# A change to a kernel

A Trainium2 kernel in raw Bass. Each change is traced through the code before it is run; then its result is given, and at the end why.

## The inputs

From the reference program:

~~~python
D_MODEL = 2048
BATCH = 1
SEQ = 256
DEPTH = 1
CHUNK = 64
Q_BLOCK = 128
MIX_WIDTH = D_MODEL
DIFF_HEADS = 4
DIFF_QK_DIM = 128
DIFF_V_DIM = 2 * DIFF_QK_DIM
DIFF_WIDTH = DIFF_HEADS * DIFF_V_DIM
GMLP_CHUNK = 128
GMLP_GROUPS = 8
GMLP_GROUP_DIM = 128
GMLP_WIDTH = GMLP_GROUPS * GMLP_GROUP_DIM
IN_DIM = 3 * DIFF_HEADS * 2 * DIFF_QK_DIM // 2 * 2 // 2 * 1 + 0
IN_DIM = 2 * (DIFF_HEADS * 2 * DIFF_QK_DIM) + DIFF_WIDTH + 2 * GMLP_WIDTH
NUM_BUCKETS = 32
MAX_DISTANCE = 128
FFN_HIDDEN = ((8 * D_MODEL // 3 + 255) // 256) * 256
PLE_DIM = 256
EPS = 1e-6
NEG_INF = -1e30
N_META = 16
POOL_WIDTH = D_MODEL
POOL_WINDOWS = (2, 4, 8, 16)
N_POOL_GROUPS = len(POOL_WINDOWS)
POOL_GROUP = POOL_WIDTH // N_POOL_GROUPS
CONV_WIDTH = D_MODEL
CONV_K = 3
N_BRANCHES = 2
FFN_HIDDEN_2 = ((8 * D_MODEL // 3 + 255) // 256) * 256
IN_PROJ_WIDTH = POOL_WIDTH + 3 * CONV_WIDTH + N_BRANCHES * D_MODEL
_drawn_inputs = setup_inputs
def setup_inputs(seed=0):
    out = dict(first_inputs(seed))
    for name, value in second_inputs(seed + 1).items():
        if name != "x":
            out[name + "_2"] = value
    return out
def setup_inputs(seed=0):
    import zlib
    import numpy as np
    out = dict(_drawn_inputs(seed))
    spreads = {}
    factors = {'lambda_k1': 2.957,
     'lambda_q2': 2.884,
     'gmlp_ln_b': 7.168,
     'norm_mix_g_2': 2.977,
     'b_gate_2': 8.0,
     'pool_scale_2': 30.933,
     'norm_ffn_g_2': 14.984,
     'norm_final_g_2': 7.719}
    for name, (base, spread) in spreads.items():
        noise = np.random.default_rng([zlib.crc32(name.encode()), seed]).standard_normal(out[name].shape)
        drawn = base * np.exp(spread * noise) if base else spread * noise
        out[name] = __import__('jax').numpy.asarray(drawn.astype(out[name].dtype))
    for name, factor in factors.items():
        out[name] = (out[name] * factor).astype(out[name].dtype)
    return out
~~~

## The kernel

This version passes the check below. Parts that the changes do not touch are left out, as marked.

~~~python
import math
from contextlib import ExitStack
import numpy as np
import concourse.bass as bass
from concourse import mybir
ALU = mybir.AluOpType
ACT = mybir.ActivationFunctionType
AXX = mybir.AxisListType.X
F32 = mybir.dt.float32
F32R = mybir.dt.float32r
P = 128
D = 2048
T = 256
META = 16
TM = META + T
KT = D // P
GC = 512
MT = GC // P
HID = 5632
HEADS = 4
# ... lines 21 to 25 left out
LINE = 512
# ... lines 27 to 29 left out
RAWS = 4
RING = 4
AHEAD = 3
V1 = {"attn": 0, "ffn": 16, "fin": 32, "mix2": 48, "ffn2": 64, "subln": 80}
# ... lines 34 to 36 left out
    def __init__(self, name, turns, kinds, pieces, reads, loads, peel=0):
        self.name, self.turns, self.kinds, self.pieces = name, turns, kinds, pieces
        self.reads = reads
        self.loads = loads
        self.peel = peel
        self.per_turn = pieces * len(kinds)
def schedule():
# ... lines 44 to 64 left out
    add("cout", 2, ["cout"] * 2, 8, ("A", "halves", n), pair("conv_out_w_2", 0))
    n += 4
    add("wo", 2, ["res_ffn2"] * 2, 8, ("B", "halves", n), pair("w_o_2", 0))
    n += 4
    ffn(add, "f2", n + 4, ("w_gate_up_2", 0), ("w_gate_up_2", HID), "w_down_2", ["tpart", "tpart", "tlast"], "token")
    g = p = 0
    for x in s:
        x.g0, x.p0 = g, p
        g += x.turns * len(x.kinds)
        p += x.turns * x.per_turn
    return s, p
def ffn(add, name, n, gate, up, down, kinds, layout):
    src = n - 4
    for c, groups in enumerate((4, 4, 3)):
        first = 4 * GC * c
        add(f"{name}_up{c}", groups, ["gate", "up"], 8, ("A", "halves", src),
            [(gate[0], 0, gate[1] + first, GC), (up[0], 0, up[1] + first, GC)], peel=0 if c else 1)
        add(f"{name}_down{c}", 2, [kinds[c]] * 2, 2 * groups, ("B", layout, n),
            [(down, first, 0, 2 * GC), (down, first, GC, 2 * GC)], peel=2 if c == 2 else 0)
        n += groups
    return n + 4 if kinds[2] == "res_gate" else n
PER = {
    "res_ffn": (2, 1, 2, 1, 1), "part": (1, 0, 0, 0, 1), "gate": (0, 1, 1, 0, 1), "up": (1, 1, 1, 1, 1),
    "plgate": (5, 2, 4, 1, 1), "ga": (0, 1, 1, 0, 1), "gbr": (0, 1, 1, 0, 1), "cv": (0, 0, 0, 0, 0),
# ... lines 89 to 99 stand in the diff
}
for _head in range(HEADS):
    for _step, _at in (("scores", 0), ("turn", 3), ("pv", 4), ("head_norm", 5)):
        _n = 1 + 5 * _head + _at
        SIDE.setdefault(("g", _n) if _n < 16 else ("u", _n - 16), []).append((_step, _head))
class Tally:
    def __init__(self, sem):
        self.sem, self.n, self.turn, self.per = sem, 0, None, 0
    def mark(self, ins):
        ins.then_inc(self.sem, 1)
        self.n += 1
    def skip(self, k=1):
# ... lines 112 to 120 stand in the diff
    if left == 1:
        run(whole, whole)
    elif left > 1:
        start = {i: t.n for i, t in tallies.items()}
        with eng.Fori(whole, seg.turns) as turn:
            for i, t in tallies.items():
                t.turn, t.per, t.n = turn, per[i], start[i] - whole * per[i]
            run(turn, None)
        for i, t in tallies.items():
            moved = t.n - (start[i] - whole * per[i])
            assert moved == per[i], (seg.name, seg.kinds, i, moved, per[i])
            t.turn, t.n = None, start[i] + left * per[i]
def bass_two_blocks(nc, ins, out):
    SEGS, TOTAL = schedule()
    with ExitStack() as ctx:
        def sem(name):
            return ctx.enter_context(nc.semaphore(name))
        def sb(name, shape, dt=F32):
            return ctx.enter_context(nc.sbuf_tensor(name, shape, dt))
        def overlay(**shapes):
            with ExitStack() as own:
                return [own.enter_context(nc.sbuf_tensor(n, s[0], s[1])) if isinstance(s, tuple) else
                        own.enter_context(nc.sbuf_tensor(n, s, F32)) for n, s in shapes.items()]
        raw = sb("raw", [P, RAWS, 4, GC])
        hi = sb("hi", [P, RING, 2, GC], F32R)
        lo = sb("lo", [P, RING, 2, GC], F32R)
        A = sb("A", [P, KT, 2 * T], F32R)
        line, _, = overlay(line=[P, HEADS, LINE], pad_line=[P, 1])
        _, ln_rows = overlay(pad_ln=[P, 4 * 2 * TM], ln_rows=[P, 2, 1024])
        _, qk = overlay(pad_qk=[P, 8 * 2 * TM], qk=[P, 16, T])
        _, xtok = overlay(pad_x=[P, 8 * 2 * TM], xtok=[P, 2, D])
        B = sb("B", [P, KT, 2 * TM], F32R)
# ... lines 153 to 167 left out
        V, U, Gt, bias, wsT, bs_row, probs, probsT, o_head = overlay(
            V=[P, 2, 1024], U=[P, 8, T], Gt=[P, 2, 1024], bias=[P, HEADS, T], wsT=[P, 8, P], bs_row=[P, 8, P],
            probs=[P, 2, 3 * P], probsT=[P, 3 * P], o_head=[P, 2, T])
        _, relb_in, meta_in, vin1, vin2, relb, onehot, lamv, rb = overlay(
            v_skip=[P, 2048 - 8], relb_in=[32, HEADS], meta_in=[META, D], vin1=[V1N, P], vin2=[V2N, P], relb=[32, HEADS, P],
# ... lines 173 to 181 left out
        skew = nc.dram_tensor("skewed_lines", [HEADS, P, LINE + 1], F32, kind="Internal").ap()
        raw_landed = [sem(f"raw_landed{i}") for i in range(RAWS)]
        hi_ready, lo_ready, pieces_used = sem("hi_ready"), sem("lo_ready"), sem("pieces_used")
        copied = sem("second_accumulators_copied")
        psum_free = sem("psum_free")
        act_ready = sem("act_ready")
# ... lines 188 to 195 stand in the diff
        block = ctx.enter_context(nc.Block())
        def gain(name, k):
            v, at = (vec1, V1[name]) if name in V1 else (vec2, V2[name])
            return v[:, bass.ds(k + at, 1)]
        def row_of(r, n):
            return r.unsqueeze(1).to_broadcast([P, n, r.shape[1]])
# ... lines 202 to 205 left out
        R = r_row[:, META:TM]
        V8 = V[:, :, :].rearrange("p a (k t) -> p (a k) t", t=T)
        o_sq = tiny[:, :, 0:T]
# ... lines 209 to 215 stand in the diff
                    return w.rearrange("g (k p) n -> p (g k) n", p=P)
                return (w[0] if len(w.shape) == 3 else w).rearrange("(k p) n -> p k n", p=P)
            for seg in SEGS:
                def run(turn, t):
                    done = 0
                    for name, row, col, step in seg.loads if seg.name != "plup" else seg.loads[::2]:
                        for q in range(max(1, seg.pieces // 2)):
                            n = turn * (seg.per_turn // 2) + seg.p0 // 2 + done
                            slot = (seg.p0 // 2 + (t or 0) * (seg.per_turn // 2) + done) % RAWS
                            done += 1
                            if not isinstance(n, int) or n >= RAWS:
                                sp.wait_ge(lo_ready, n * 2 - 2 * RAWS + 2)
                            if seg.name == "plup":
                                src = weights(name)[:, :, col:col + 2 * GC].rearrange("p k (c n) -> p c k n", c=2)
                                for c in range(2):
                                    sp.dma_start(raw[:, slot, 2 * c:2 * c + 2, :], src[:, c]).then_inc(raw_landed[slot], 8 * 2)
                            else:
                                k = row // P + 4 * q
                                sp.dma_start(raw[:, slot, :, :], weights(name)[:, k:k + 4, bass.ds(turn * step + col, GC)]
                                             ).then_inc(raw_landed[slot], 16)
                assert seg.turns == 1 or seg.peel >= seg.turns - 1 or seg.per_turn // 2 % RAWS == 0, seg.name
                turns_of(sp, seg, {}, run)
        PLUP = next(s for s in SEGS if s.name == "plup")
        def landed(n):
            extra = [sum(16 for u in range(2) if (PLUP.p0 // 2 + u) % RAWS == s) for s in range(RAWS)]
            first = PLUP.p0 // 2
            slot = n % RAWS
            return 16 * (n // RAWS + 1) + (extra[slot] if n >= first else 0)
        @block.gpsimd
        def _(pool):
            pool.memset(ident[:, :], 0.0).then_inc(consts_set, 1)
            pool.memset(ones[:, :], 1.0).then_inc(consts_set, 1)
# ... lines 248 to 258 stand in the diff
            if "cv" in seg.kinds:
# ... lines 260 to 284 stand in the diff
            asked, given, ready = Tally(to_act), Tally(to_dve), Tally(act_ready)
            own, pe_out, pe_in = Tally(s_step), Tally(pe_done), Tally(s_to_pe)
            loads_by = {"copied": 0}
            def wait(tally):
                act.wait_ge(tally.sem, tally.now())
# ... lines 290 to 302 stand in the diff
            act.dma_start(meta_in[:, :], ins["meta_tokens_2"]).then_inc(early_landed, 16)
            for j, name in enumerate(("lambda_q1", "lambda_k1", "lambda_q2", "lambda_k2")):
                act.dma_start(lamv[:, j, :], ins[name].to_broadcast([P, P])).then_inc(early_landed, 16)
            act.dma_start(p_in[:, :, :], ins["p"][0, 0].rearrange("(a p) d -> p a d", p=P)).then_inc(early_landed, 16)
            def split(n, slot):
                raw_slot = slot // 2 % RAWS
                if isinstance(n, int):
                    act.wait_ge(raw_landed[raw_slot], landed(n // 2))
                elif slot % 2 == 0 or slot < AHEAD:
                    act.wait_ge(raw_landed[raw_slot], turn_landed(n, slot))
                if not isinstance(n, int) or n >= RING:
                    act.wait_ge(pieces_used, n - RING + 1)
                act.activation(hi[:, slot % RING], raw[:, raw_slot, 2 * (slot % 2):2 * (slot % 2) + 2, :],
                               ACT.Copy).then_inc(hi_ready, 1)
            def turn_landed(n, slot):
                s = slot % (2 * RAWS)
                late = 16 * sum((PLUP.p0 // 2 + u) % RAWS == s // 2 for u in range(2)) if slot > PLUP.p0 else 0
                return (n - s) * (16 // (2 * RAWS)) + 16 + late
            def copy_second(G, end, b0):
                act.wait_ge(pieces_used, end)
                act.wait_ge(psum_free, G)
                wait(ready)
                act.activation(pb_copy[:, :, :], ps[:, b0:b0 + 4, T:2 * T], ACT.Copy).then_inc(copied, 1)
            def high_parts(buf, k, a, src, name, n=MT):
# ... lines 327 to 333 stand in the diff
                    act.wait_ge(psum_free, G + 1)
                    x = Gt[:, :, gi * GC:(gi + 1) * GC]
                    given.mark(act.activation(x, x, ACT.Gelu_apprx_tanh))
                    return
                if kind == "u":
                    act.wait_ge(psum_free, G + 1)
                    x = U[:, k:k + 4, :]
# ... lines 341 to 346 stand in the diff
                    ready.skip()
                    return
                if kind == "tlast":
                    act.wait_ge(psum_free, G + 1)
                    for a in range(2):
                        last = act.activation(pb_copy[:, 2 * a:2 * a + 2, :], HT[:, a, gi * GC:(gi + 1) * GC].rearrange(
                            "p (a b) -> p a b", a=2), ACT.Square, accum_out=small[:, 40 + 4 * a + gi:41 + 4 * a + gi])
# ... lines 354 to 365 stand in the diff
                    asked.skip()
                    wait_alone(asked)
                    given.mark(act.activation(some(A, k, 4, 0, T), some(h, k, 4, 0, T), ACT.Copy))
                    ready.skip()
                elif kind == "gate":
# ... lines 371 to 373 left out
                elif kind in ("up", "cb", "cout"):
                    asked.skip()
                    wait_alone(asked)
                    given.mark(act.activation(some(A if kind == "cb" else B, k, 4, 0, T), work[:, :, :], ACT.Copy))
                    ready.skip()
# ... lines 379 to 387 stand in the diff
                    given.mark(high_parts(B, k, META, lambda i: some(h, k + i, 1, 0, T), "mix2"))
                    ready.skip()
                elif kind in ("ga", "gbr"):
                    asked.skip()
                    wait_alone(asked)
                    for i in range(MT):
                        last = act.activation((G1 if kind == "ga" else G2)[:, bass.ds(k + i, 1), :], work[:, i:i + 1, :],
                                              ACT.Sigmoid, bias=gain("bgate", k + i + (0 if kind == "ga" else KT)))
# ... lines 396 to 404 left out
            def side(step, G):
                if step == "lines":
# ... lines 407 to 409 left out
                    pe_in.mark(act.activation(line[:, 2:4, :], ps[:, 6:8, :], ACT.Copy))
                    wait(pe_in)
# ... lines 412 to 414 left out
                elif step == "read_bias":
                    act.wait_ge(skew_written, 16)
                    src = bass.AP(tensor=skew.tensor, offset=P - 1, ap=[[LINE, P], [P * (LINE + 1), HEADS], [1, T]])
                    act.dma_start(bias[:, :, :], src).then_inc(bias_landed, 16)
                elif step == "turn_ws":
# ... lines 420 to 424 left out
                    act.dma_start(bs_row[:, :, :].rearrange("p g i -> p (g i)"),
                                  ins["gmlp_b"].rearrange("a g i -> a (g i)").to_broadcast([P, 1024])).then_inc(late_landed, 16)
                    act.dma_start(ln_rows[:, 0, :], ins["gmlp_ln_g"].to_broadcast([P, 1024])).then_inc(late_landed, 16)
                    act.dma_start(ln_rows[:, 1, :], ins["gmlp_ln_b"].to_broadcast([P, 1024])).then_inc(late_landed, 16)
# ... lines 429 to 461 left out
                elif step in ("turn_h0", "turn_h1"):
                    pe_out.skip()
                    wait(pe_out)
                    b0 = 4 * ((G + 1) % 2)
# ... lines 466 to 470 left out
                    if half:
                        act.dma_start(gfin_row[:, :], ins["norm_final_g_2"].unsqueeze(0).to_broadcast([P, D])).then_inc(late_landed, 16)
                else:
# ... lines 474 to 484 left out
                    elif name == "turn":
                        pe_out.skip()
                        wait(pe_out)
                        pe_in.mark(act.activation(probsT[:, :], ps[:, 6, 0:3 * P], ACT.Copy))
                    elif name == "pv":
# ... lines 490 to 492 left out
                        pe_in.mark(act.activation(o_sq[:, :, :], o_head[:, :, :], ACT.Square))
                    elif name == "head_norm":
# ... lines 495 to 501 left out
                        if hd % 2:
                            ready.skip()
            pe_out.skip(5)
            for c in range(4):
                asked.skip()
# ... lines 507 to 512 stand in the diff
                    own.mark(act.activation(pb_copy[:, :, :], xtok[:, a, b * 1024:(b + 1) * 1024].rearrange("p (k t) -> p k t", k=4),
                                            ACT.Square, accum_out=small[:, 2 + c:3 + c]))
# ... lines 515 to 523 left out
            walk(act, {1: asked, 2: given, 3: ready}, split, evacuate, side, last)
        @block.vector
        def _(dve):
            own, asked, given, ready = Tally(v_step), Tally(to_act), Tally(to_dve), Tally(act_ready)
            pe_out, pe_in, second = Tally(pe_done), Tally(v_to_pe), Tally(copied)
            def wait(tally):
                dve.wait_ge(tally.sem, tally.now())
            def step(ins):
                own.mark(ins)
                wait(own)
            def hand(ins):
                asked.mark(ins)
            def split(n, slot):
                dve.wait_ge(hi_ready, n + 1)
                if not isinstance(n, int) or n >= RING:
                    dve.wait_ge(pieces_used, n - RING + 1)
                dve.tensor_tensor(lo[:, slot % RING], raw[:, slot // 2 % RAWS, 2 * (slot % 2):2 * (slot % 2) + 2, :],
                                  hi[:, slot % RING], ALU.subtract).then_inc(lo_ready, 1)
            def add_halves(G, b0, to):
# ... lines 543 to 545 left out
                dve.tensor_tensor(to, ps[:, b0:b0 + 4, 0:T], pb_copy[:, :, :], ALU.add).then_inc(psum_free, 1)
                dve.wait_ge(psum_free, G + 1)
            def low_parts(buf, k, a, src, name, n=MT):
                for i in range(n):
                    last = dve.scalar_tensor_tensor(out=buf[:, bass.ds(k + i, 1), a + (T if a == 0 else TM):a + (T if a == 0 else TM) + T],
                                                    in0=src(i), scalar=gain(name, k + i), in1=buf[:, bass.ds(k + i, 1), a:a + T],
                                                    op0=ALU.mult, op1=ALU.subtract)
                return last
# ... lines 554 to 560 stand in the diff
                    for a in range(2):
                        last = dve.tensor_scalar((V if kind == "v" else Gt)[:, a, gi * GC:(gi + 1) * GC], ps[:, b0 + a, :],
                                                 r_tok[:, a:a + 1], None, ALU.mult)
# ... lines 564 to 566 left out
                elif kind == "u":
                    dve.wait_ge(pieces_used, end)
                    dve.tensor_tensor(U[:, k:k + 4, :], ps[:, b0:b0 + 2, :].rearrange("p b (m t) -> p (b m) t", m=2), Rm,
                                      ALU.mult).then_inc(psum_free, 1)
                    given.skip()
                elif kind == "qk":
                    add_halves(G, b0, work[:, :, :])
                    pe_in.mark(dve.tensor_tensor(qk[:, k:k + 4, :], work[:, :, :], Rm, ALU.mult))
                elif kind in ("res_ffn", "res_ffn2"):
                    hk = some(h, k, 4, 0, T)
                    if kind == "res_ffn2":
# ... lines 578 to 586 stand in the diff
                elif kind == "part":
# ... lines 588 to 597 stand in the diff
                elif kind in ("gate", "ga", "gbr"):
# ... lines 599 to 629 stand in the diff
                    given.skip()
                    wait(given)
                    ready.mark(low_parts(B, k, META, lambda i: some(h, k + i, 1, 0, T), "mix2"))
                elif kind == "u2":
# ... lines 634 to 639 stand in the diff
                        step(dve.tensor_tensor(nxt[:, :, 2 * d - 1:TM], cur[:, :, 2 * d - 1:TM], cur[:, :, d - 1:TM - d], ALU.add))
                        cur, nxt = nxt, win_c if nxt is win_b else win_b
                        d *= 2
# ... lines 643 to 648 stand in the diff
                    for i in range(MT):
                        last = dve.scalar_tensor_tensor(out=G1[:, k + i, :], in0=work[:, i, :], scalar=gain("pscale", k + i),
                                                        in1=G1[:, k + i, :], op0=ALU.mult, op1=ALU.mult)
                    step(last)
                elif kind in ("cv", "cg"):
                    dve.wait_ge(pieces_used, end)
                    to = cvv if kind == "cv" else cvg
                    dve.tensor_tensor(to[:, :, :], ps[:, b0:b0 + 4, 0:TV], row_of(r_row[:, VT0:TM], MT), ALU.mult).then_inc(psum_free, 1)
# ... lines 657 to 662 stand in the diff
                                x = cvg[:, i, tap:tap + T]
                                last = (dve.tensor_scalar(cvo[:, i, :], x, c, None, ALU.mult) if tap == 0 else
                                        dve.scalar_tensor_tensor(out=cvo[:, i, :], in0=x, scalar=c, in1=cvo[:, i, :],
                                                                 op0=ALU.mult, op1=ALU.add))
                            step(last)
                elif kind in ("tpart", "tlast"):
                    dve.wait_ge(pieces_used, end)
                    x = HT[:, :, bass.ds(gi * GC, GC)]
                    dve.tensor_tensor(x, x, ps[:, b0:b0 + 2, :], ALU.add).then_inc(psum_free, 1)
# ... lines 672 to 675 left out
            def finish_split(buf, k):
                given.skip()
                wait(given)
                ready.mark(dve.tensor_tensor(some(buf, k, 4, T, 2 * T), work[:, :, :], some(buf, k, 4, 0, T), ALU.subtract))
            def rsqrt(var, mid, r, src, scale, free=None):
                ins_ = dve.tensor_scalar(var, src, scale, EPS, ALU.mult, ALU.add)
# ... lines 682 to 684 left out
                step(dve.tensor_tensor(mid, r, r, ALU.mult))
                step(dve.tensor_tensor(mid, mid, var, ALU.mult))
                step(dve.tensor_scalar(mid, mid, -0.5, 1.5, ALU.mult, ALU.add))
# ... lines 688 to 693 stand in the diff
                        last = dve.tensor_scalar(rb[:, a, :], ones[:, :], r_tok[:, a:a + 1], None, ALU.mult)
                    pe_in.mark(last)
                    pe_out.skip()
                    wait(pe_out)
                    pe_in.mark(dve.tensor_copy(R, ps[:, 3, 0:T]))
                    wait(pe_in)
# ... lines 700 to 709 left out
                elif what == "meta_rstd":
                    wait(given)
                    pe_in.mark(dve.tensor_reduce(tiny[:, 1, 0:META], tiny[:, 0, 0:KT * META].rearrange("p (k t) -> p t k", k=KT),
# ... lines 713 to 716 left out
                    pe_in.mark(dve.tensor_copy(r_row[:, 0:META], rstd_meta[:, :]))
# ... lines 718 to 725 left out
                    step(dve.tensor_scalar(small[:, 20:22], vec1[:, V1["subln"]:V1["subln"] + 2], 1.0 - LAM_INIT, None, ALU.mult))
# ... lines 727 to 752 left out
                elif what == "gate_mix":
                    wait(pe_in)
# ... lines 755 to 769 left out
                elif what == "split_meta":
                    dve.wait_ge(pieces_used, PLUP.p0)
                    hand(dve.tensor_tensor(metaT[:, :, :], metaT[:, :, :], vec1[:, V1["mix2"]:V1["mix2"] + KT].unsqueeze(2)
                                           .to_broadcast([P, KT, META]), ALU.mult))
# ... lines 774 to 776 left out
                elif what == "ffn_rstd":
# ... lines 778 to 782 left out
                    wait(pe_in)
                elif what == "double_rstd":
# ... lines 785 to 793 left out
                    wait(pe_in)
                elif what in ("turn_h0", "turn_h1"):
                    pe_out.skip()
                    if what == "turn_h1":
                        dve.wait_ge(s_to_pe, 1 + 2 * HEADS + 2)
                else:
# ... lines 800 to 824 left out
                    elif name == "turn":
# ... lines 826 to 830 left out
                    elif name == "head_norm":
# ... lines 832 to 841 left out
                        if hd % 2:
                            ready.mark(last)
                        else:
                            step(last)
            dve.memset(sumsq[:, :, :], 0.0)
            pe_out.skip()
            wait(pe_out)
# ... lines 849 to 864 stand in the diff
            def last():
                wait(given)
                step(dve.tensor_reduce(small[:, 58:60], small[:, 40:48].rearrange("p (a g) -> p a g", a=2), AXX, ALU.add))
# ... lines 868 to 872 left out
            walk(dve, {0: own, 1: asked, 2: given, 3: ready, 4: second}, split, evacuate, side, last)
        @block.tensor
        def _(pe):
            done, v_in, s_in = Tally(pe_done), Tally(v_to_pe), Tally(s_to_pe)
            def wait(tally):
                pe.wait_ge(tally.sem, tally.now())
            pe.wait_ge(consts_set, 3)
# ... lines 880 to 887 stand in the diff
                for a in range(2):
                    last = pe.transpose(ps[:, k // 2, (k % 2) * T + a * P:(k % 2) * T + (a + 1) * P],
# ... lines 890 to 896 stand in the diff
                return lo[:, slot % RING, kk, m * P:(m + 1) * P]
            def piece(seg, g, j, slot, b0, gi):
                buf, layout, _ = seg.reads
                X = {"A": A, "B": B, "PT": PT}[buf]
                for kk in range(2):
                    k = 2 * j + kk + (4 * g if seg.name == "pool" else 0)
                    first = j == 0 and kk == 0
                    final = j == seg.pieces - 1 and kk == 1
                    if layout == "token":
                        for a in range(2):
                            Xh, Xl = X[:, k, a * P:(a + 1) * P], X[:, k, T + a * P:T + (a + 1) * P]
                            to = ps[:, b0 + a, :]
                            pe.matmul(to, Xh, hi[:, slot % RING, kk, :], start=first, stop=False)
                            pe.matmul(to, Xh, lo[:, slot % RING, kk, :], start=False, stop=False)
                            last = pe.matmul(to, Xl, hi[:, slot % RING, kk, :], start=False, stop=final)
                        continue
                    for m in range(MT):
                        Wh, Wl = high(slot, kk, m), low(slot, kk, m)
                        if layout in ("halves", "wide_halves") or (layout == "conv" and seg.kinds[g] == "cb"):
                            if layout == "halves":
                                Xh, both, to = X[:, k, 0:T], X[:, k, 0:2 * T], ps[:, b0 + m, :]
                            else:
                                Xh = X[:, k, META:TM]
                                both = X[:, k, :].rearrange("p (s t) -> p s t", s=2)[:, :, META:TM]
                                to = ps[:, b0 + m, :].rearrange("p (s t) -> p s t", s=2)
                            pe.matmul(to, Wh, both, start=first, stop=False)
                            last = pe.matmul(ps[:, b0 + m, 0:T], Wl, Xh, start=False, stop=final)
                        elif layout == "packed":
                            Xh, Xl = X[:, k, 0:T], X[:, k, T:2 * T]
                            to = ps[:, b0 + m // 2, (m % 2) * T:(m % 2 + 1) * T]
# ... lines 927 to 929 left out
                        else:
                            t0 = 0 if layout == "wide" else VT0
                            Xh, Xl = X[:, k, t0:TM], X[:, k, TM + t0:2 * TM]
                            to = ps[:, b0 + m, 0:TM - t0]
                            pe.matmul(to, Wh, Xh, start=first, stop=False)
                            pe.matmul(to, Wh, Xl, start=False, stop=False)
                            last = pe.matmul(to, Wl, Xh, start=False, stop=final)
# ... lines 937 to 942 stand in the diff
                    done.mark(last)
                elif what == "row_rstd":
                    v_in.skip()
                    wait(v_in)
# ... lines 947 to 951 left out
                elif what == "turn_ws":
                    v_in.skip()
                    wait(v_in)
# ... lines 955 to 959 left out
                elif what == "meta_rstd":
                    v_in.skip()
                    wait(v_in)
                    done.mark(pe.matmul(ps[:, 7, 0:META], ones[:, :], tiny[:, 1, 0:META], start=True, stop=True))
                    v_in.skip()
                elif what == "layer_norm":
                    v_in.skip()
                elif what == "spatial":
                    wait(v_in)
# ... lines 969 to 977 left out
                elif what == "turn_p":
                    wait(v_in)
# ... lines 980 to 984 left out
                    wait(v_in)
                elif what in ("ffn_rstd", "double_rstd"):
                    b = 4 * ((G + 1) % 2)
                    pe.wait_ge(act_ready, seg.reads[2] + 4)
                    pe.wait_ge(psum_free, G)
# ... lines 990 to 993 left out
                    wait(v_in)
                elif what in ("turn_h0", "turn_h1"):
                    b0, half = 4 * ((G + 1) % 2), int(what[-1])
                    pe.wait_ge(psum_free, G)
# ... lines 998 to 1004 left out
                elif isinstance(what, tuple):
                    name, hd = what
                    if name == "scores":
                        if hd == 0:
                            v_in.skip(4)
                            wait(v_in)
# ... lines 1011 to 1016 left out
                    elif name == "turn":
                        wait(v_in)
# ... lines 1019 to 1036 left out
            for seg in SEGS:
                def run(turn, t):
                    for g, kind in enumerate(seg.kinds):
                        G = turn * len(seg.kinds) + seg.g0 + g
                        b0 = 4 * ((seg.g0 + g + (t or 0) * len(seg.kinds)) % 2)
                        if seg.name == "v" and g == 0:
                            pe.wait_ge(to_act, 4)
                        elif not isinstance(G, int) or G >= 2:
                            pe.wait_ge(psum_free, G - 1)
                        if t == 0 and g == 0 and seg.name == "qk":
                            wait(v_in)
                            wait(s_in)
                        for j in range(seg.pieces):
                            n = turn * seg.per_turn + seg.p0 + g * seg.pieces + j
                            slot = seg.p0 + g * seg.pieces + j + (t or 0) * seg.per_turn
# ... lines 1052 to 1070 left out
def kernel(**inputs):
# ... lines 1072 to 1074 left out
    arrays, ins = {}, {}
    for name in _INS + ["bucket_onehot"]:
        a = np.ascontiguousarray(inputs[name]) if name in inputs else bucket_onehot()
        arrays[f"in_{name}_dram"] = a
        ins[name] = nc.dram_tensor(f"in_{name}_dram", a.shape, mybir.dt.from_np(a.dtype), kind="ExternalInput").ap()
# ... lines 1080 to 1083 left out
~~~

## The check

Each version is built for the chip and then run in the instruction-level simulator with its race detector on. The run must end, and the outputs must be finite and agree with the reference within bounds. A version can fail by a data race, a semaphore race, a deadlock, NaN or inf, wrong values, a read of memory that it has not written, or a refusal by the build. The simulator fills memory that was never written with NaN and refuses most reads of bytes that still belong to an earlier tile.

## Change 1, to the kernel above

~~~diff
--- before.py
+++ after.py
@@ -89,11 +89,13 @@
     "cg": (4, 0, 0, 0, 0), "cb": (1, 1, 1, 1, 1), "cout": (1, 1, 1, 1, 1), "res_ffn2": (3, 1, 2, 1, 1),
     "tpart": (0, 0, 0, 0, 0),
 }
+MORE = {"res_ffn": 2, "res_ffn2": 2, "part": 1, "res_gate": 1, "gate": 1, "up": 1, "plgate": 3, "ga": 1, "gbr": 1,
+        "cg": 1, "cb": 1, "cout": 1, "u2": 2, "cv": 0}
 SIDE = {
     ("v", 1): ["lines"], ("v", 3): ["row_rstd"], ("v", 5): ["read_bias"], ("v", 7): ["turn_ws"], ("v", 9): ["meta_rstd"],
     ("v", 11): ["lambda"],
-    ("g", 15): ["layer_norm"],
-    ("u", 12): ["spatial"],
+    ("u", 7): ["layer_norm"],
+    ("u", 13): ["spatial"],
     ("u", 15): ["gate_mix", "turn_p"],
     ("f1_up0", 6): ["ffn_rstd"], ("f2_up0", 6): ["ffn_rstd"], ("f2_up0", 7): ["turn_h0"], ("f2_up0", 15): ["turn_h1"],
     ("plup", 3): ["split_meta"], ("ga", 6): ["double_rstd"],
@@ -112,9 +114,9 @@
         self.n += k
     def now(self):
         return self.n if self.turn is None else self.turn * self.per + self.n
-def turns_of(eng, seg, tallies, run):
+def turns_of(eng, seg, tallies, run, lead=0):
     per = [sum(PER.get(kind, (0,) * 5)[i] for kind in seg.kinds) for i in range(5)]
-    whole = seg.turns if seg.turns == 1 else min(seg.turns, seg.peel)
+    whole = seg.turns if seg.turns == 1 else min(seg.turns, max(seg.peel, lead))
     for t in range(whole):
         run(t, t)
     left = seg.turns - whole
@@ -188,8 +190,8 @@
         v_step, s_step = sem("v_step"), sem("s_step")
         to_act, to_dve = sem("to_act"), sem("to_dve")
         v_to_pe, s_to_pe, pe_done = sem("v_to_pe"), sem("s_to_pe"), sem("pe_done")
-        consts_set, vecs_landed, x_landed, early_landed = (
-            sem("consts_set"), sem("vecs_landed"), sem("x_landed"), sem("early_landed"))
+        consts_set, vecs_landed, early_landed = sem("consts_set"), sem("vecs_landed"), sem("early_landed")
+        x_landed = [sem(f"x_landed{i}") for i in range(2)]
         skew_written, bias_landed, late_landed, stored = (
             sem("skew_written"), sem("bias_landed"), sem("late_landed"), sem("stored"))
         NVECS, NEARLY = 9, 9
@@ -209,7 +211,16 @@
         r_tok = small[:, 0:2]
         @block.sync
         def _(sp):
-            sp.dma_start(xtok[:, :, :], ins["x"][0].rearrange("(a p) d -> p a d", p=P)).then_inc(x_landed, 16)
+            for name, src in (("attn", ins["attn_norm_g"][0]), ("ffn", ins["ffn_norm_g"][0]), ("fin", ins["final_norm_g"]),
+                              ("mix2", ins["norm_mix_g_2"]), ("ffn2", ins["norm_ffn_g_2"]), ("subln", ins["subln_g"][0])):
+                n = src.shape[0] // P
+                sp.dma_start(vin1[V1[name]:V1[name] + n, :], src.rearrange("(k p) -> k p", p=P)).then_inc(vecs_landed, 16)
+            sp.dma_start(vin2[0:32, :], ins["b_gate_2"].rearrange("(k p) -> k p", p=P)).then_inc(vecs_landed, 16)
+            sp.dma_start(vin2[32:48, :], ins["pool_scale_2"].rearrange("(k p) -> k p", p=P)).then_inc(vecs_landed, 16)
+            sp.dma_start(vin2[48:96, :], ins["conv_w_2"].rearrange("c (k p) -> (c k) p", p=P)).then_inc(vecs_landed, 16)
+            for c in range(2):
+                sp.dma_start(xtok[:, :, c * 1024:(c + 1) * 1024],
+                             ins["x"][0].rearrange("(a p) d -> p a d", p=P)[:, :, c * 1024:(c + 1) * 1024]).then_inc(x_landed[c], 16)
             def weights(name):
                 w = ins[name]
                 if name == "pool_w_2":
@@ -248,11 +259,6 @@
             pool.wait_ge(consts_set, 2)
             pool.affine_select(out=ident[:, :], in_=ident[:, :], compare_op=ALU.not_equal, fill=1.0,
                                base=0, pattern=[[-1, P]], channel_multiplier=1).then_inc(consts_set, 1)
-        def split_pieces(seg, turn, t, g, piece):
-            at = seg.p0 + g * seg.pieces + piece + AHEAD
-            n = turn * seg.per_turn + at
-            slot = at + (t or 0) * seg.per_turn
-            return n, slot
         def first_tile(seg, turn, g):
             if seg.kinds == ["gate", "up"]:
                 return turn * MT
@@ -260,25 +266,39 @@
                 return turn * 2 * MT + g // 3 * MT
             return (turn * len(seg.kinds) + g) * MT
         def walk(eng, tallies, split, evacuate, side, last):
-            for n in range(AHEAD):
-                split(n, n)
+            at = {"split": AHEAD}
             for seg in SEGS:
                 def run(turn, t):
+                    base = seg.p0 + (t or 0) * seg.per_turn
+                    def split_to(end):
+                        while at["split"] < end:
+                            n = turn * seg.per_turn + seg.p0 + at["split"]
+                            if not isinstance(n, int) or n < TOTAL:
+                                split(n, base + at["split"])
+                            at["split"] += 1
                     for g, kind in enumerate(seg.kinds):
+                        G = turn * len(seg.kinds) + seg.g0 + g
                         for j in range(seg.pieces):
-                            n, slot = split_pieces(seg, turn, t, g, j)
-                            if not isinstance(n, int) or n < TOTAL:
-                                split(n, slot)
-                            G = turn * len(seg.kinds) + seg.g0 + g
+                            p = g * seg.pieces + j
+                            split_to(p + 1 + AHEAD)
                             if j == seg.pieces - 1:
-                                end = turn * seg.per_turn + seg.p0 + (g + 1) * seg.pieces
+                                left = [MORE.get(kind, 0)]
+                                def more():
+                                    left[0] -= 1
+                                    split_to(at["split"] + 1)
+                                end = turn * seg.per_turn + seg.p0 + p + 1
                                 b0 = 4 * ((seg.g0 + g + (t or 0) * len(seg.kinds)) % 2)
-                                evacuate(kind, G, end, b0, turn * len(seg.kinds) + g, first_tile(seg, turn, g))
-                            if t == 0:
-                                for step in SIDE.get((seg.name, g * seg.pieces + j), ()):
+                                evacuate(kind, G, end, b0, turn * len(seg.kinds) + g, first_tile(seg, turn, g), more)
+                                assert left[0] == 0, (kind, left)
+                            if t is not None and t == 0:
+                                for step in SIDE.get((seg.name, p), ()):
                                     side(step, G)
-                assert seg.turns <= max(1, seg.peel) + 1 or seg.per_turn % (2 * RAWS) == 0, seg.name
-                turns_of(eng, seg, tallies, run)
+                    at["split"] -= seg.per_turn
+                lead = 0
+                if seg.turns > 1:
+                    steady = AHEAD + MORE.get(seg.kinds[-1], 0)
+                    lead = 0 if at["split"] == steady else 1
+                turns_of(eng, seg, tallies, run, lead)
             last()
         @block.scalar
         def _(act):
@@ -290,13 +310,7 @@
             def wait_alone(tally):
                 act.wait_ge(tally.sem, tally.now())
                 act.nop(nofuse=True)
-            for name, src in (("attn", ins["attn_norm_g"][0]), ("ffn", ins["ffn_norm_g"][0]), ("fin", ins["final_norm_g"]),
-                              ("mix2", ins["norm_mix_g_2"]), ("ffn2", ins["norm_ffn_g_2"]), ("subln", ins["subln_g"][0])):
-                n = src.shape[0] // P
-                act.dma_start(vin1[V1[name]:V1[name] + n, :], src.rearrange("(k p) -> k p", p=P)).then_inc(vecs_landed, 16)
-            act.dma_start(vin2[0:32, :], ins["b_gate_2"].rearrange("(k p) -> k p", p=P)).then_inc(vecs_landed, 16)
-            act.dma_start(vin2[32:48, :], ins["pool_scale_2"].rearrange("(k p) -> k p", p=P)).then_inc(vecs_landed, 16)
-            act.dma_start(vin2[48:96, :], ins["conv_w_2"].rearrange("c (k p) -> (c k) p", p=P)).then_inc(vecs_landed, 16)
+            act.wait_ge(x_landed[1], 16)
             act.dma_start(relb_in[:, :], ins["rel_bias"]).then_inc(early_landed, 16)
             act.dma_start(onehot[:, :], ins["bucket_onehot"]).then_inc(early_landed, 16)
             act.dma_start(ws_in[:, :, :], ins["gmlp_ws"][0].rearrange("g i j -> i g j")).then_inc(early_landed, 16)
@@ -327,7 +341,9 @@
                 for i in range(n):
                     last = act.activation(buf[:, bass.ds(k + i, 1), a:a + T], src(i), ACT.Copy, scale=gain(name, k + i))
                 return last
-            def evacuate(kind, G, end, b0, gi, k):
+            def evacuate(kind, G, end, b0, gi, k, more):
+                if kind == "cg":
+                    more()
                 if kind in ("v", "cv", "cg", "tpart"):
                     return
                 if kind == "g":
@@ -341,6 +357,8 @@
                     given.mark(act.activation(x, x, ACT.Gelu_apprx_tanh))
                     return
                 if kind == "u2":
+                    more()
+                    more()
                     asked.skip()
                     wait(asked)
                     given.mark(act.activation(some(A, k, 4, 0, T), work[:, :, :], ACT.Copy))
@@ -354,12 +372,15 @@
                     given.mark(last)
                     return
                 copy_second(G, end, b0)
+                if kind not in ("qk", "plup", "pool"):
+                    more()
                 if kind in ("qk", "part", "plup", "pool"):
                     return
                 if kind in ("res_ffn", "res_ffn2"):
                     asked.skip()
                     wait_alone(asked)
                     given.mark(act.activation(pb_copy[:, :, :], some(h, k, 4, 0, T), ACT.Square))
+                    more()
                     given.mark(high_parts(A, k, 0, lambda i: some(h, k + i, 1, 0, T), "ffn" if kind == "res_ffn" else "ffn2"))
                     ready.skip()
                 elif kind == "res_gate":
@@ -379,9 +400,11 @@
                 elif kind == "plgate":
                     act.wait_ge(psum_free, G + 1)
                     given.mark(act.activation(pb_copy[:, :, :], work[:, :, :], ACT.Sigmoid))
+                    more()
                     asked.skip()
                     wait_alone(asked)
                     given.mark(act.activation(work[:, :, :], some(h, k, 4, 0, T), ACT.Square))
+                    more()
                     asked.skip()
                     wait_alone(asked)
                     given.mark(act.activation(pb_copy[:, :, :], some(h, k, 4, 0, T), ACT.Square))
@@ -507,6 +530,8 @@
                 wait(asked)
                 given.mark(high_parts(A, 4 * c, 0, lambda i: h[:, 4 * c + i:4 * c + i + 1, :], "attn"))
                 ready.skip()
+                if c < AHEAD:
+                    split(c, c)
             for a in range(2):
                 for b in range(2):
                     c = 2 * a + b
@@ -554,7 +579,7 @@
             def add_squares(src, row):
                 step(dve.tensor_reduce(tiny[:, row, 0:T], by_token(src), AXX, ALU.add))
                 step(dve.tensor_tensor(sumsq[:, row, :], sumsq[:, row, :], tiny[:, row, 0:T], ALU.add))
-            def evacuate(kind, G, end, b0, gi, k):
+            def evacuate(kind, G, end, b0, gi, k, more):
                 Rm = row_of(R, MT)
                 if kind == "v" or kind == "g":
                     dve.wait_ge(pieces_used, end)
@@ -578,9 +603,11 @@
                         step(dve.tensor_tensor(hk, hk, row_of(r_fin[:, :], MT), ALU.mult))
                     add_halves(G, b0, work[:, :, :])
                     hand(dve.tensor_tensor(hk, hk, work[:, :, :], ALU.add))
+                    more()
                     given.skip()
                     wait(given)
                     add_squares(pb_copy[:, :, :], 0)
+                    more()
                     given.skip()
                     wait(given)
                     ready.mark(low_parts(A, k, 0, lambda i: some(h, k + i, 1, 0, T), "ffn" if kind == "res_ffn" else "ffn2"))
@@ -588,10 +615,12 @@
                     hk = some(h, k, 4, 0, T)
                     add_halves(G, b0, work[:, :, :])
                     step(dve.tensor_tensor(hk, hk, work[:, :, :], ALU.add))
+                    more()
                 elif kind == "res_gate":
                     hk = some(h, k, 4, 0, T)
                     add_halves(G, b0, work[:, :, :])
                     hand(dve.tensor_tensor(hk, hk, work[:, :, :], ALU.add))
+                    more()
                     given.skip()
                     wait(given)
                     ready.mark(dve.tensor_tensor(some(A, k, 4, T, 2 * T), hk, some(A, k, 4, 0, T), ALU.subtract))
@@ -599,31 +628,37 @@
                     add_halves(G, b0, work[:, :, :])
                     hand(dve.tensor_tensor(work[:, :, :], work[:, :, :], Rm, ALU.mult))
                     given.skip()
+                    more()
                 elif kind in ("up", "cb"):
                     add_halves(G, b0, work[:, :, :])
                     step(dve.tensor_tensor(work[:, :, :], work[:, :, :], Rm, ALU.mult))
                     hand(dve.tensor_tensor(work[:, :, :], work[:, :, :], (silu_s if kind == "up" else cvo)[:, :, :], ALU.mult))
+                    more()
                     finish_split(B if kind == "up" else A, k)
                 elif kind == "cout":
                     add_halves(G, b0, work[:, :, :])
                     step(dve.tensor_tensor(work[:, :, :], work[:, :, :], some(G2, k, 4, 0, T), ALU.mult))
                     hand(dve.tensor_tensor(work[:, :, :], work[:, :, :], some(G1, k, 4, 0, T), ALU.add))
+                    more()
                     finish_split(B, k)
                 elif kind == "plup":
                     add_halves(G, b0, UP[:, k:k + 4, :])
                 elif kind == "plgate":
                     hk = some(h, k, 4, 0, T)
                     add_halves(G, b0, work[:, :, :])
+                    more()
                     given.skip()
                     wait(given)
                     step(dve.tensor_tensor(pb_copy[:, :, :], pb_copy[:, :, :], some(UP, k, 4, 0, T), ALU.mult))
                     hand(dve.tensor_tensor(hk, hk, pb_copy[:, :, :], ALU.add))
+                    more()
                     given.skip()
                     wait(given)
                     add_squares(work[:, :, :], 0)
                     for i in range(MT):
                         last = dve.tensor_scalar(some(h, k + i, 1, 0, T), some(h, k + i, 1, 0, T), gain("fin", k + i), None, ALU.mult)
                     hand(last)
+                    more()
                     given.skip()
                     wait(given)
                     add_squares(pb_copy[:, :, :], 1)
@@ -634,6 +669,7 @@
                     dve.wait_ge(pieces_used, end)
                     dve.tensor_tensor(win_a[:, :, :], ps[:, b0:b0 + 4, 0:TM], row_of(r_row[:, :], MT), ALU.mult).then_inc(psum_free, 1)
                     dve.wait_ge(psum_free, G + 1)
+                    more()
                     w, cur, nxt = WINDOWS[gi], win_a, win_b
                     d = 1
                     while d < w:
@@ -643,6 +679,7 @@
                     wait(given)
                     hand(dve.scalar_tensor_tensor(out=work[:, :, :], in0=cur[:, :, META:TM], scalar=1.0 / w,
                                                   in1=win_a[:, :, META:TM], op0=ALU.mult, op1=ALU.subtract))
+                    more()
                     finish_split(A, k)
                 elif kind == "pool":
                     add_halves(G, b0, work[:, :, :])
@@ -657,6 +694,7 @@
                     if kind == "cg":
                         dve.wait_ge(psum_free, G + 1)
                         step(dve.tensor_tensor(cvg[:, :, :], cvg[:, :, :], cvv[:, :, :], ALU.mult))
+                        more()
                         for tap in range(3):
                             for i in range(MT):
                                 c = gain("conv", k + i + tap * KT)
@@ -688,6 +726,8 @@
                 return dve.tensor_tensor(r, r, mid, ALU.mult)
             def side(what, G):
                 if what == "lines":
+                    dve.wait_ge(early_landed, 16 * NEARLY)
+                    pe_in.mark(dve.tensor_copy(relb[:, :, :], relb_in[:, :].unsqueeze(2).to_broadcast([32, HEADS, P])))
                     pe_out.skip()
                 elif what == "row_rstd":
                     for a in range(2):
@@ -849,16 +889,22 @@
             dve.tensor_copy(vec1[:, :], ps[:, 7, 0:V1N])
             pe_in.mark(dve.tensor_copy(vec2[:, :], ps[:, 7, P:P + V2N]))
             wait(pe_in)
-            dve.wait_ge(early_landed, 16 * NEARLY)
-            pe_in.mark(dve.tensor_copy(relb[:, :, :], relb_in[:, :].unsqueeze(2).to_broadcast([32, HEADS, P])))
+            def x_low(c):
+                given.skip()
+                wait(given)
+                ready.mark(low_parts(A, 4 * c, 0, lambda i: h[:, 4 * c + i:4 * c + i + 1, :], "attn"))
             for c in range(4):
                 pe_out.skip()
                 wait(pe_out)
                 hand(dve.tensor_copy(h[:, 4 * c:4 * c + 4, :], ps[:, 2 * c:2 * c + 2, :].rearrange("p b (k t) -> p (b k) t", k=2)))
-            for c in range(4):
-                given.skip()
-                wait(given)
-                ready.mark(low_parts(A, 4 * c, 0, lambda i: h[:, 4 * c + i:4 * c + i + 1, :], "attn"))
+                if c == 1:
+                    x_low(0)
+            split(0, 0)
+            x_low(1)
+            split(1, 1)
+            x_low(2)
+            split(2, 2)
+            x_low(3)
             dve.wait_ge(s_step, 4)
             step(dve.tensor_tensor(small[:, 58:60], small[:, 2:6:2], small[:, 3:6:2], ALU.add))
             step(rsqrt(small[:, 36:38], small[:, 38:40], r_tok, small[:, 58:60], 1.0 / D))
@@ -880,8 +926,9 @@
             pe.wait_ge(vecs_landed, 16 * NVECS)
             pe.transpose(ps[:, 7, 0:V1N], vin1[:, :], ident[0:V1N, 0:V1N])
             done.mark(pe.transpose(ps[:, 7, P:P + V2N], vin2[:, :], ident[0:V2N, 0:V2N]))
-            pe.wait_ge(x_landed, 16)
             for k in range(KT):
+                if k % 8 == 0:
+                    pe.wait_ge(x_landed[k // 8], 16)
                 if k == KT - 2:
                     v_in.skip()
                     wait(v_in)
@@ -890,7 +937,6 @@
                                         xtok[:, a, k * P:(k + 1) * P], ident[:, :])
                 if k % 4 == 3:
                     done.mark(last)
-            v_in.skip()
             def high(slot, kk, m):
                 return hi[:, slot % RING, kk, m * P:(m + 1) * P]
             def low(slot, kk, m):
@@ -937,6 +983,7 @@
                 last.then_inc(pieces_used, 1)
             def side(seg, what, G):
                 if what == "lines":
+                    v_in.skip()
                     wait(v_in)
                     for hd in range(HEADS):
                         last = pe.matmul(ps[:, (2, 3, 6, 7)[hd], :], relb[:, hd, :], onehot[:, :], start=True, stop=True)
~~~

### Trace

1. Hunks in order.
 - `MORE` added; `layer_norm` moves from ("g", 15) to ("u", 7), `spatial` from ("u", 12) to ("u", 13).
 - `turns_of` gains `lead`, which can peel a turn.
 - `x_landed` becomes two semaphores.
 - Sync now issues nine vector loads and two half loads of `xtok`.
 - `split_pieces` goes; `walk` keeps a running `at["split"]` and passes `more` to `evacuate`.
 - ACT drops the nine loads and waits on `x_landed[1]`.
 - ACT `evacuate` calls `more`; ACT splits 0 to 2 inside its prologue.
 - Vector `evacuate` calls `more`; the `relb` copy moves to side step "lines"; the prologue interleaves `x_low` and `split`.
 - PE waits `x_landed[k // 8]`; its `v_in.skip()` moves to "lines".

2. Vector loads. Six plus three DMAs of 16 on `vecs_landed` give 144 = 16 * `NVECS`. ACT's remaining early loads are rel_bias, onehot, ws, meta, four lambdas and p: nine, so 16 * `NEARLY` holds. The Trainium skill's DMA page says only the full count proves that data landed; both waits ask for the full sum.

3. `xtok` halves. Half c covers columns c*1024 on, which is k = 8c..8c+7; PE waits `x_landed[0]` at k=0 and `x_landed[1]` at k=8. ACT's squares read both halves. ACT waits `x_landed[1]` directly, and `x_landed[0]` through PE's `done`, the vector copy of h and `asked`. Closed.

4. Prologue order. Could the vector engine and ACT wait in a ring? Vector copies h chunks 0 and 1 and hands both; `x_low(0)` wants given 1, which ACT marks after asked 1. Then come chunks 2 and 3, `split(0,0)` (hi_ready 1, issued after ACT's c=0), `x_low(1)`, and so on. ACT splits c only after marking c, and splits below 4 need no `pieces_used`. `to_act` still reaches 4 for PE's first v group. No ring.

5. `v_to_pe` count. The vec2 copy is mark 1, awaited at k = 14. The relb copy is now marked in "lines", and PE skips and waits 2 in "lines". No marks fall between in the printed lines. The early wait there covers onehot before PE's matmul.

6. `more` counts. ACT res_ffn: one after `copy_second`, one after the square; vector two. plgate 3 and 3, u2 2 and 2, cg 1 and 1, gate, up, ga, gbr, cb, cout, part and res_gate 1 and 1. `assert left[0] == 0` holds on both.

7. Can a deep split deadlock? At a group's end, splits run through index end+2. The first extra, end+3, waits `pieces_used >= end`, already met. The second waits end+1, so PE must run piece 0 of the next group, which asks `psum_free >= G`: the earlier groups, already freed. The third (plgate) needs pieces 0 and 1. At a segment's edge these read k = 0..3, the first ready group of the four. PE's exact per-piece `act_ready` wait is left out, but `ffn_rstd` waiting for `reads[2] + 4` only at piece 6 fits a gradual wait. No fault on the printed lines.

8. Loops. f1_up0 enters with `at` = 5 against a steady 4, and is peeled by 1; then turns 1 to 3 loop, starting and ending at 4. down0 ("part") enters at 4, steady 4, so lead 0. f2_down0 (tpart, steady 3) enters at 4, so one turn is peeled and the second is run as an int. f2_up1 enters at 3, peels one, loops three. Slots in a loop are p0 + `at`; per_turn 16 is 0 mod 8, so `turn_landed` stays right. f1_down2 before plup has peel 2, so its look-ahead into plup uses integers and `landed`. The last segment has peel 2 and `n < TOTAL` stops it. Closed.

9. The moved `layer_norm`. What memory does it need, and is that memory alive at ("u", 7)? `turn_ws` at ("v", 7) issues `act.dma_start(ln_rows[:, 0, :], ins["gmlp_ln_g"]...)` and row 1 from `gmlp_ln_b`, on `late_landed`. These are the layer norm's scale and shift, whose reader is step "layer_norm" (its body is left out).

10. Where `ln_rows` lies. `overlay` opens its tensors and frees them, so line, ln_rows, qk, xtok and `B = sb("B", [P, KT, 2 * TM], F32R)` start from one base. Row k of B is 544 words. `pad_ln=[P, 4 * 2 * TM]` is 2176 words = 4 rows, so `ln_rows` (2048 words) covers 2176 to 4224, inside B rows 4 to 7 (2176 to 4352). `line` covers rows 0 to 3, and `qk` starts at `pad_qk` = row 8.

11. Who writes B rows 4 to 7, and when? The attention result is 4 heads * 256 = 8 rows of 128, two per head. A is still read by segments g and u, so results cannot go there before u ends; `head_norm` marks `act_ready` for every second head, one group of four rows. The write itself is left out, but the pads fit only B: heads 0 and 1 over `line`, heads 2 and 3 over `ln_rows`, and gMLP over `qk` from row 8.

12. Timing. `_n = 1 + 5 * _head + _at`. Head 2: head_norm at 1+10+5 = 16, so ("u", 0). Head 3: 21, so ("u", 5). Before the change `layer_norm` ran at ("g", 15), the step just ahead of ("u", 0). After it, both writes to rows 4 to 7 precede `layer_norm` at ("u", 7).

13. Two consequences. First, the layer norm's g and b are read after attention values replaced them. Second, ordering: the DMA writes of `ln_rows` are known to have landed only through a wait on `late_landed`. The reader's wait belongs to `layer_norm`, formerly ahead of head_norm 2; now it follows. `early_landed`, `bias_landed` and the step semaphores say nothing about these DMAs, and the DMA page orders nothing but through the completion semaphore. So head 2's write of B rows 4 and 5 and the DMA write of the same bytes have no order on the printed lines. An earlier `late_landed` wait could stand in left-out lines; then the failure would be a refused read of `ln_rows` instead.

14. `spatial` at ("u", 13) keeps its place after `layer_norm` in all tallies, since every engine takes its steps from `SIDE`; nothing further is visible.

15. Weighing. Splits, counts, prologue and peeling close. The move of `layer_norm` past head_norm 2 and 3 breaks the lifetime of `ln_rows`. The unordered pair, DMA into `ln_rows` against head_norm's write to B at ("u", 0), comes before the corrupted read at ("u", 7), so a race report is expected first, with a refused read as the second possibility.

Verdict before the run: it fails with a data race (chance of passing: 10 in 100).

### Result

The version failed with a data race.

~~~text
RaceCondition: Single-core race (core 0)
WRITE(B) without proper synchronization with prior op WRITE(ln_rows) that updates late_landed to 32, but this WRITE only waited on late_landed >= 0. The prior op is SDMA packets on HWDGE queue of Activation (qActDynamicHW) engines 0,1,2,3,4,5,6,7,8,9,10,11,12,13,14,15 (#12 on engine 0).
Prior Instruction I-2229 : ACT DMACopy out=[dt.float32@ln_rows_set:[[2048, 128], [1, 1024]]] in=[dt.float32@in_gmlp_ln_g_dram_set:[[0, 128], [1, 1024]]] queue=qActDynamicHW mode=Copy oob_is_err=True cce_op=AluOpType.bypass single_packet=False ant_dge_precooked=True  update:S[late_landed]+=16
Current Instruction I-2474 : ACT Activation wait:S[to_act]>=20 out=[dt.float32r@B_set+2176:[[8704, 128], [1, 256]]] in=[dt.float32@o_head_set:[[512, 128], [1, 256]], 0, dt.float32@small_set+20:[[64, 128], [1, 1]], 0] func=ActivationFunctionType.Copy 
~~~

## Trying a fix

Steps 10 to 13 found it: the B write at 2176 (4 * 544) is head 2's at ("u", 0), racing the `gmlp_ln_g` DMA. `layer_norm` must precede it. Shifting `ln_rows` fails: below it the results of heads 0 and 1 take B rows 0 to 3 before ("u", 7), and above it lies `qk`, so ("g", 15) returns.

~~~diff
--- before.py
+++ after.py
@@ -95,5 +95,5 @@
     ("v", 1): ["lines"], ("v", 3): ["row_rstd"], ("v", 5): ["read_bias"], ("v", 7): ["turn_ws"], ("v", 9): ["meta_rstd"],
     ("v", 11): ["lambda"],
-    ("u", 7): ["layer_norm"],
+    ("g", 15): ["layer_norm"],
     ("u", 13): ["spatial"],
     ("u", 15): ["gate_mix", "turn_p"],
~~~

At ("g", 15) the layer norm reads `ln_rows` before head 2's result covers B rows 4 and 5 at ("u", 0), and likely waits for `late_landed` there. Every engine walks `SIDE`, so the step order equals the passing kernel's; `spatial` at ("u", 13) crosses no other step. The remaining risk is a second fault that the race hid, in the deeper splits, the peeled turns or the later `relb` copy; the counts of these close on the printed lines. Chance of passing: 84 in 100.

The patched version passed the check.

The run confirms that no race, deadlock or wrong value is left in the simulator; the patched version was not run on a chip. The patch cures the fault. It gives up the later place of `layer_norm` and keeps the rest of the change, `spatial` at ("u", 13) included, though no run tested those hunks one by one. The body of `layer_norm` is left out; that it carries the wait on `late_landed` is inferred from the two runs, whose versions differ only in the place of this step.

## Why change 1 failed

The deciding rule comes from the Trainium skill's page "DMA: Bandwidth & Descriptors": only the completion semaphore's full count shows that a DMA has landed. That ACT issued both the DMA and the later write does not order them. Before the change, `layer_norm` at ("g", 15), with its likely wait on `late_landed`, stood ahead of head 2's write.

A chip would be harmed (not run): if the left-out body of `layer_norm` is the reader of `ln_rows`, as its name and the loads suggest, the layer norm at ("u", 7) would read attention values even if the DMA had landed long before.

The trace in hindsight. The trace's verdict was right, and so was its choice of a race over a refused read. Steps 10 to 13 decided it: the overlay arithmetic (2176 words, rows 4 to 7) and the step time 16 for head 2 both hold. The message does not reach head 3 at 21.

One phrase is too strong: step 7 calls the first extra split's wait "already met", but for `cg` and `u2` ACT calls `more()` before any wait in `evacuate`, so there the split itself waits for the group's last piece. That is harmless, since PE needs only earlier splits to finish the group.

Steps 11 and 13 rested on left-out lines: the `head_norm` store to `B` and the `late_landed` wait inside `layer_norm`. The message shows the store and settles the doubt in step 13, since no earlier wait on `late_landed` covered it. Step 7 left PE's `act_ready` wait open and step 8 inferred the segment order around plup; the patched version, which keeps that splitting code, ran through without a deadlock.

To carry over. When a step is moved later in a schedule and it reads a buffer overlaid on another tensor, compute which step next writes those bytes, and check that the step's read is still ordered before that write, and that every DMA into the buffer is too, by the completion wait that the step carries or by another one.
